# A change to a kernel

A Trainium2 kernel in raw Bass for eight cores. Each change is traced through the code before it is run; then its result is given, and at the end why.

## The inputs

From the reference program:

~~~python
D_MODEL = 1024
BATCH = 8
SEQ = 2048
DEPTH = 1
DEC_BATCH = 128
DEC_SEQ = 8
PAST_LEN = 16384
POOL_WINDOWS = (2, 4, 8, 16)
N_POOL_GROUPS = len(POOL_WINDOWS)
POOL_GROUP = D_MODEL // 8
D_POOL = N_POOL_GROUPS * POOL_GROUP
POOL_BUF = max(POOL_WINDOWS) - 1
HEAD_DIM = 128
D_HGRN = D_MODEL
N_HEADS = D_HGRN // HEAD_DIM
CHUNK = 64
D_FF = ((8 * D_MODEL // 3 + 255) // 256) * 256
D_IN = D_POOL + 4 * D_HGRN + 2 * D_MODEL
ALPHA = (2.0 * DEPTH) ** 0.25
BETA = (8.0 * DEPTH) ** -0.25
LN_EPS = 1e-5
RMS_EPS = 1e-6
def setup_inputs(seed: int = 0) -> dict:
    key = jax.random.key(seed)
    ks = jax.random.split(key, 24)
    nrm = lambda k, shape, s: jax.random.normal(k, shape, jnp.float32) * s
    Dl = DEPTH
    return {
        "x_prompt": nrm(ks[0], (BATCH, SEQ, D_MODEL), 1.0),
        "x_sample": nrm(ks[1], (DEC_BATCH, DEC_SEQ, D_MODEL), 1.0),
        "state_pool": nrm(ks[2], (Dl, DEC_BATCH, POOL_BUF, D_POOL), 1.0),
        "state_hgrn": nrm(ks[3], (Dl, DEC_BATCH, N_HEADS, HEAD_DIM, HEAD_DIM), 0.5),
        "c_prompt": nrm(ks[4], (BATCH, D_MODEL), 1.0),
        "c_sample": nrm(ks[5], (DEC_BATCH, D_MODEL), 1.0),
        "w_ada": nrm(ks[6], (Dl, D_MODEL, 6 * D_MODEL), 0.5 * D_MODEL ** -0.5),
        "b_ada": nrm(ks[7], (Dl, 6 * D_MODEL), 0.01),
        "w_in": nrm(ks[8], (Dl, D_MODEL, D_IN), D_MODEL ** -0.5),
        "w_pool_grp": nrm(ks[9], (Dl, N_POOL_GROUPS, POOL_GROUP, POOL_GROUP), POOL_GROUP ** -0.5),
        "pool_scale": 1.0 + nrm(ks[10], (Dl, D_POOL), 0.1),
        "lb_logits": nrm(ks[11], (Dl + 1, D_HGRN), 0.1),
        "hgrn_norm_w": 1.0 + nrm(ks[12], (Dl, D_HGRN), 0.1),
        "w_a": nrm(ks[13], (Dl, D_POOL, D_MODEL), BETA * D_POOL ** -0.5),
        "w_b": nrm(ks[14], (Dl, D_HGRN, D_MODEL), BETA * D_HGRN ** -0.5),
        "w_out": nrm(ks[15], (Dl, D_MODEL, D_MODEL), BETA * D_MODEL ** -0.5),
        "ln1_g": 1.0 + nrm(ks[16], (Dl, D_MODEL), 0.1),
        "ln1_b": nrm(ks[17], (Dl, D_MODEL), 0.01),
        "w_gate": nrm(ks[18], (Dl, D_MODEL, D_FF), D_MODEL ** -0.5),
        "w_up": nrm(ks[19], (Dl, D_MODEL, D_FF), D_MODEL ** -0.5),
        "w_down": nrm(ks[20], (Dl, D_FF, D_MODEL), BETA * D_FF ** -0.5),
        "ln2_g": 1.0 + nrm(ks[21], (Dl, D_MODEL), 0.1),
        "ln2_b": nrm(ks[22], (Dl, D_MODEL), 0.01),
    }
~~~

## The kernel

This version passes the check below. Parts that the changes do not touch are left out, as marked.

~~~python
import numpy as np
from contextlib import ExitStack
import concourse.bass as bass
import concourse.mybir as mybir
from concourse.bass_utils import run_bass_kernel_spmd
F32 = mybir.dt.float32
BF16 = mybir.dt.bfloat16
I32 = mybir.dt.int32
AF = mybir.ActivationFunctionType
ALU = mybir.AluOpType
ALPHA = 2.0 ** 0.25
LN_EPS = 1e-5
EPS2 = LN_EPS / (ALPHA * ALPHA)
RMS_EPS = 1e-6
NCORE = 8
NT = 2176
NWB = 6
# ... lines 18 to 23 stand in the diff
    dout = lambda n, s: nc.dram_tensor(n, list(s), F32, kind="ExternalOutput").ap()
    d_xT = din("xT", [128, 8, NT])
    d_cT = din("cT", [128, 8, 17])
    d_badaT = din("badaT", [128, 48])
    d_wada = din("wada", [24, 128, 2048])
    d_win = din("win", [18, 128, 2048])
    d_wpg = din("wpg", [128, 512])
    d_wma = din("wma", [8, 128, 1536])
    d_wmb = din("wmb", [8, 128, 2048])
    d_wo = din("wo", [4, 128, 2048])
    d_wgu = din("wgu", [22, 128, 2048])
    d_wd = din("wd", [16, 128, 1408])
    d_small = din("small", [128, 64])
    d_consts = din("consts", [128, NCONS])
    d_spT = din("spT", [128, 4, 16, 15])
    d_shg = din("shg", [16, 8, 128, 128])
    o_yT = dout("yT", [128, 8, NT])
    o_zpp = dout("zpp", [128, 4, 15])
    o_zps = dout("zps", [128, 4, 16, 15])
    o_nhp = dout("nhp", [8, 128, 128])
    o_nhs = dout("nhs", [16, 8, 128, 128])
    d_x1 = nc.dram_tensor("x1s", [128, 8, NT], F32, kind="Internal").ap()
    es = ExitStack()
    with es:
        ARENA_F = 53200
        arena = es.enter_context(nc.sbuf_tensor("arena", [128, ARENA_F], F32))
# ... lines 50 to 59 left out
        v3 = lambda a, n0: a.rearrange("p (a b) -> p a b", a=n0)
# ... lines 61 to 69 left out
        MODT = v3(carve(48 * 17, F32), 48)
# ... lines 71 to 73 left out
        LNC = carve(64, F32)
# ... lines 75 to 81 left out
        UT = v3(carve(8 * NT, BF16), 8)
        HT = UT
# ... lines 84 to 114 left out
        XIN = [v3(carve_at(yhg_off + i * 16384, 4096, F32), 8) for i in range(2)]
# ... lines 116 to 135 left out
        XR = [v3(carve_at(yhg_off, 4096, F32), 8), v3(carve_at(yhg_off + 16384, 4096, F32), 8), v3(carve_at(g_off, 4096, F32), 8)]
        RBQ = [carve_at(x2_off + 12288 + i * 1024, 512, BF16) for i in range(8)]
        TS1 = carve_at(x2_off + 12288 + 8192, 1024, F32)
        late_off = yhg_off + 64 * 1024
        AT, S_off = [], late_off + 12 * 1024
        for u in range(22):
            row = []
            for ti in range(4):
# ... lines 144 to 151 left out
                row.append(carve_at(off, 512, BF16))
            row.append(carve_at(S_off + u * 256, 128, BF16))
            AT.append(row)
# ... lines 155 to 161 left out
        XD = [carve_at(wbf_off, 4096, F32), carve_at(wbf_off + 16384, 4096, F32)]
        XD += [carve_at(yhg_off + i * 16384, 4096 if i < 2 else 1024, F32) for i in range(3)]
        XD = [v3(a, 8) for a in XD]
# ... lines 165 to 178 left out
        mrow8 = lambda pk: MODT[:, pk:pk + 8, 1:17].unsqueeze(3).to_broadcast([128, 8, 16, 8])
        x8 = lambda a: a.rearrange("p k (a b) -> p k a b", a=16)
        units, UI = [], {}
        def unit(kind, i, src, nel):
            UI[(kind, i)] = len(units)
            units.append((src, nel))
# ... lines 185 to 198 left out
        for u in range(22):
            unit("gu", u, d_wgu[u], 2048)
# ... lines 201 to 206 left out
        for w in range(NU):
            sl = w % NSTG if w < wd0 else w % 2
            cnt[sl] = cnt.get(sl, 0) + 1
            stg_slot.append(sl)
            stg_cnt.append(cnt[sl])
            last_in.append(prev.get(sl))
            prev[sl] = w
        wslot = lambda w: WBF[w % NWB] if w < wd0 else WD[w - wd0]
        HJ = [(h, t) for h in range(8) for t in range(5)]
# ... lines 216 to 218 left out
        for i in range(NJ):
            KV0.append(a)
            ST0.append(b)
            SB0.append(c)
            NP.append(d)
# ... lines 224 to 227 left out
        KV0.append(a)
        ST0.append(b)
        SB0.append(c)
        NP.append(d)
        prevP = lambda i: i - 1 if HJ[i][1] else None
        RO, RI, RC = [], {}, []
        def ring(kind, i, sem, v):
            RI[(kind, i)] = len(RO)
            RO.append((kind, i))
            RC.append((sem, v))
# ... lines 238 to 257 left out
        for i in range(24):
            freed[UI[("ada", i)]] = ("mod", i + 1)
        for h in range(8):
            freed[UI[("q", h)]] = ("pg", 5 * h + 5)
            freed[UI[("v", h)]] = ("pv", 5 * h + 5)
        for i in range(2):
            freed[UI[("pool", i)]] = ("z", 10 * (i + 1))
        HQ = [("b", j, ti) for j in range(2) for ti in range(5)] + [("a", j, ti) for j in range(2) for ti in range(5)]
        HQ += [(ab, j, ti) for j in range(2, 7) for ti in range(5) for ab in "ab"]
        HQ += [(ab, 7, ti) for ab in "ba" for ti in range(5)]
        HX = {key: x for x, key in enumerate(HQ)}
        HPAIR = [[(0, 1), (2, 7)][x % 2] for x in range(10)] + [[(0, 1), (2, 3), (4, 5), (6, 7)][x % 4] for x in range(10, 80)]
        for x, (ab, j, ti) in enumerate(HQ):
            freed[UI[("m" + ab, j)]] = ("mg", 2 * x + 2)
        zb = [("z", q) for q in range(8)] + [("h", 0), ("z", 8), ("z", 9), ("z", 10), ("h", 1), ("z", 11), ("z", 12), ("h", 2), ("z", 13)]
        zb += [("z", 14), ("z", 15), ("h", 3), ("z", 16), ("h", 4), ("z", 17), ("h", 5), ("z", 18), ("z", 19)] + [("h", x) for x in range(6, 10)]
        ZB, ypos = [], {zb.index(("z", min(19, y + 4 + y // 10))): y for y in range(13)}
        ypos.update({zb.index(("z", 19)): 13, zb.index(("h", 6)): 14, zb.index(("h", 7)): 16, zb.index(("h", 8)): 17, zb.index(("h", 9)): 19})
        yn = 0
        for k, st in enumerate(zb):
            ZB.append(st)
            while k in ypos and yn <= ypos[k]:
                ZB.append(("y", yn))
                yn += 1
        assert yn == 20
# ... lines 283 to 292 stand in the diff
        FO += [(u, ti) for u in range(4, 22) for ti in range(5)]
        FSET += [f % 4 for f in range(NEARLY, 110)]
        FPREV, before = [], {}
        for f in range(110):
            FPREV.append(before.get(FSET[f]))
            before[FSET[f]] = f
            freed[UI[("gu", FO[f][0])]] = ("ff", 2 * f + 2)
        names = ["cst", "sml", "ctl", "bad", "wpl", "setup", "sct", "wpgc", "co", "mod", "modt", "modx", "cast", "xi0", "xi1", "u", "us",
                 "pf", "pq", "pg", "pv", "ktt", "att", "kv", "po", "rs", "rb",
                 "th", "fa", "qs", "kc", "sg", "os", "vt", "sb", "s0b", "np",
                 "pp", "rr", "rp", "kt", "qd", "qx", "am", "st", "sa", "t1", "nv", "y", "rsc",
                 "q2", "vx", "s0p", "s0l", "s0s", "nps",
                 "z", "zc", "za", "mt", "yp", "ypa", "zs", "zsl0", "zsl1", "zsl2", "zsl3", "zpo", "zso", "dv",
                 "mg", "ta", "tm", "mrg", "out", "xo", "rbq", "lns", "lnv", "lnc", "lnb", "lnm", "lnx", "ht", "xa", "xsp",
                 "xr0", "xr1", "xr2", "ff", "fs", "at", "dn", "xd", "xl0", "xl1", "xl2", "xl3", "xl4", "yl", "yst"]
        names += ["stg%d" % i for i in range(NSTG)]
        s = {n: es.enter_context(nc.semaphore(n)) for n in names}
        LAGS = {0: (3, 6, 4, 7), 1: (1, 3, 2, 4)}
# ... lines 311 to 330 stand in the diff
        def _(e):
            def unit_ready(w):
                e.wait_ge(s["cast"], w + 1)
            def rbank(kind, i):
                idx = RI[(kind, i)]
                if idx >= NRING:
                    sem, v = RC[idx - NRING]
                    e.wait_ge(s[sem], v)
                return PS[idx % NRING]
            def mm8(out, wv, col, act, c0, n, sem, kc=8):
                for k in range(kc):
                    i = e.matmul(out, lhsT=wv[:, k, col:col + 128], rhs=act[:, k, c0:c0 + n], start=k == 0, stop=k == kc - 1)
                i.then_inc(sem, 1)
            def mods(i):
                w = UI[("ada", i)]
                unit_ready(w)
                wv = v3(wslot(w), 8)
                bk = rbank("mod", i)
                for jj in range(2):
                    for k in range(8):
                        m = e.matmul(bk[:, jj * 17:(jj + 1) * 17], lhsT=wv[:, k, jj * 128:(jj + 1) * 128], rhs=SCT[:, k, :], start=k == 0, stop=k == 7)
                m.then_inc(s["mod"], 1)
            def scores(i):
                h, t = HJ[i]
                nt = TILES[t][1] // 128
# ... lines 356 to 361 left out
                for ti in range(nt):
# ... lines 363 to 367 left out
                for ti in range(nt):
# ... lines 369 to 390 left out
            def outs(i):
                h, t = HJ[i]
                nt = TILES[t][1] // 128
# ... lines 394 to 397 left out
                if t < 4:
                    e.wait_ge(s["sb"], SB0[i] + 2)
                    for ti in range(nt):
# ... lines 401 to 414 left out
            def sums(i):
                nt = TILES[HJ[i][1]][1] // 128
# ... lines 417 to 419 left out
                for ti in range(nt):
                    m = e.matmul(PS[4][:, 256 + ti:257 + ti], lhsT=OSQ[:, ti * 128:(ti + 1) * 128], rhs=ONESB[:, 0:1], start=True, stop=True)
                m.then_inc(s["rs"], 1)
            def spread(i):
                h, t = HJ[i]
                nt = TILES[t][1] // 128
                bk = rbank("rb", i)
                e.wait_ge(s["nv"], 15 * (h + 1))
                for ti in range(nt):
# ... lines 429 to 495 left out
                    for ti in range(n // 128):
                        for k in range(8):
                            m = e.matmul(bk[:, ti * 128:(ti + 1) * 128], lhsT=UT[:, k, c0 + ti * 128:c0 + (ti + 1) * 128], rhs=vo[:, k, 0:128], start=k == 0, stop=k == 7)
                    m.then_inc(s["pv"], 1)
                if 0 <= it - 2 < NJ:
                    sums(it - 2)
                if 0 <= it - LAGY < NJ:
                    spread(it - LAGY)
                if i < NJ and t == 4:
                    mods(8 + 2 * h)
                    mods(9 + 2 * h)
                if NJ + 2 <= it < NJ + 2 + NZD:
                    pool_in(it - NJ - 2)
            e.wait_ge(s["modt"], 24)
            for kind, x in ZB:
                if kind == "z" and x >= NZD:
                    pool_in(x)
                elif kind == "y":
                    pool_out(x)
                elif kind == "h":
                    if x == 0:
                        e.wait_ge(s["y"], NJ)
                    half(x)
            e.wait_ge(s["za"], 20)
            e.wait_ge(s["ypa"], 20)
            for x in range(10, 80):
# ... lines 522 to 528 stand in the diff
                    if k == 0 and c:
                        e.wait_ge(s["lnv"], c)
                    for z_ in range(2):
                        e.wait_ge(s["rbq"], 2 * m + 1 + z_)
                        for tt in range(nt):
                            i = e.matmul(PS[4][:, 4 * z_ + tt:4 * z_ + tt + 1], lhsT=ring_[2 * (m % 4) + z_][:, tt * 128:(tt + 1) * 128], rhs=ONESB[:, 0:1], start=k == 0 and z_ == 0 and tt == 0, stop=k == 7 and z_ == 1 and tt == nt - 1)
                    i.then_inc(s["lns"], 1)
                else:
                    e.wait_ge(s["lnc"], c + 1)
                    if c:
                        e.wait_ge(s["lnx"], 4 * c)
                    for z_ in range(2):
                        for tt in range(nt):
                            for q in range(3):
                                i = e.matmul(PS[6 + z_][:, tt * 128:(tt + 1) * 128], lhsT=SPL[:, q, 4 * z_ + tt:4 * z_ + tt + 1].to_broadcast([128, 128]), rhs=IDB, start=q == 0, stop=q == 2)
                        i.then_inc(s["lnb"], 1)
            def gate_up(f):
                u, ti = FO[f]
                c0, n = TILES[ti]
                unit_ready(UI[("gu", u)])
# ... lines 549 to 555 stand in the diff
                mm8(PS[b0 + 1][:, :n], v3(wv[:, 1024:2048], 8), 0, HT, c0, n, s["ff"])
            e.wait_ge(s["mrg"], 40)
# ... lines 558 to 564 stand in the diff
                        e.wait_ge(s["xo"], o - 1)
                    mm8(PS[o % 2][:, :n], v3(wslot(UI[("wo", j // 2)]), 8), (j % 2) * 128, MRG, c0, n, s["out"])
                for part in steps.get(o, []):
                    ln_part(0, part)
                if o == 40:
                    e.wait_ge(s["xo"], 40)
                for f in FSTEP.get(o, []):
                    gate_up(f)
            e.wait_ge(s["lnx"], 20)
            for f in range(NEARLY, 110):
                gate_up(f)
            e.wait_ge(s["at"], 110)
            steps = ln_steps(1, "pair")
            for d in range(max(steps) + 1):
                if d < 40:
                    ti, j = d // 8, d % 8
                    c0, n = TILES[ti]
                    unit_ready(UI[("wd", 2 * j + 1)])
                    if d >= 4:
                        e.wait_ge(s["xd"], d - 3)
                    for kc in range(22):
                        wv = v3(WD[2 * j + kc // 11], 11)
                        i = e.matmul(PS[d % 4][:, :n], lhsT=wv[:, kc % 11, :], rhs=AT[kc][ti], start=kc == 0, stop=kc == 21)
                    i.then_inc(s["dn"], 1)
                for part in steps.get(d, []):
                    ln_part(1, part)
        @block.scalar
        def _(e):
# ... lines 593 to 605 left out
            def copy_kt(i):
                nt = TILES[HJ[i][1]][1] // 128
# ... lines 608 to 611 left out
                e.activation(out=KTT[:, :nt, :], in_=pkb[:, :nt, :], func=AF.Copy).then_inc(s["kc"], 1)
# ... lines 613 to 711 left out
                e.wait_ge(s["yp"], y + 1)
                e.activation(out=YPOOL[:, g, c0:c0 + n], in_=PS[3 + y % 2][:, :n], func=AF.Identity, scale=PSC[:, g:g + 1]).then_inc(s["ypa"], 1)
            def half(x):
                n = TILES[HQ[x][2]][1]
                e.wait_ge(s["mg"], 2 * x + 2)
                if x >= 4:
                    e.wait_ge(s["tm"], x - 3)
                e.activation(out=TA[x % 4][:, :n], in_=PS[HPAIR[x][1]][:, :n], func=AF.Tanh, scale=0.5).then_inc(s["ta"], 1)
            e.wait_ge(s["os"], NJ)
            for k, (kind, x) in enumerate(ZB):
                if kind == "z":
                    pool_evict(x)
                    if x in (2, 4, 6):
                        cast_to(UI[("mb", 0)] + x // 2 - 1)
                elif kind == "y":
                    pool_scale(x)
                else:
                    half(x)
            for x in range(10, 80):
                half(x)
                ab, j, ti = HQ[x]
                if x in (11, 13):
                    cast_to(UI[("ma", 2)] + (x == 13))
                if 2 <= j < 7 and ab == "a" and ti in (1, 3):
                    cast_to(UI[("ma" if ti == 1 else "mb", j + 1)])
                if j == 7 and (ab, ti) in (("b", 2), ("a", 0)):
# ... lines 738 to 749 stand in the diff
                    e.activation(out=ring_[2 * (m % 4) + 1][:, :n], in_=X[:, k, :n], func=AF.Square).then_inc(s["rbq"], 1)
                    return
                e.wait_ge(s["lnx"], 4 * c + k + 1)
                for kk in (2 * k, 2 * k + 1):
                    if which:
                        e.activation(out=X[:, kk, :n], in_=X[:, kk, :n], func=AF.Identity, scale=LG2[:, kk:kk + 1], bias=LB2[:, kk:kk + 1]).then_inc(s["yl"], 1)
                    elif ti < 4:
                        e.activation(out=HT[:, kk, TILES[ti][0]:TILES[ti][0] + n], in_=X[:, kk, :n], func=AF.Identity, scale=GS[:, kk:kk + 1], bias=BS[:, kk:kk + 1]).then_inc(s["ht"], 1)
            def gate(f):
                n = TILES[FO[f][1]][1]
                e.wait_ge(s["ff"], 2 * f + 1)
                if f >= 2:
                    e.wait_ge(s["at"], f - 1)
                e.activation(out=TF[f % 2][:, :n], in_=PS[2 * FSET[f]][:, :n], func=AF.Silu).then_inc(s["fs"], 1)
            e.wait_ge(s["mrg"], 40)
            e.wait_ge(s["modx"], 6)
            steps = ln_steps(0, "act")
            for o in range(51):
                for part in steps.get(o, []):
                    ln_part(0, part)
                if o in (2, 4):
                    cast_to(UI[("gu", o // 2 - 1)])
                if o == 39:
                    cast_to(UI[("gu", 3)])
                if o in (41, 43):
                    cast_to(UI[("gu", o // 2 - 16)])
                for f in FSTEP.get(o, []):
                    gate(f)
            for f in range(NEARLY, 110):
                gate(f)
                if FO[f][1] == 2:
                    u = FO[f][0]
                    cast_to(UI[("gu", u + 4)] if u < 18 else UI[("wd", u - 18)])
            e.wait_ge(s["at"], 110)
# ... lines 784 to 790 left out
        def _(e):
            TT = lambda out, in0, in1, op: e.tensor_tensor(out=out, in0=in0, in1=in1, op=op)
# ... lines 793 to 798 left out
            def seq(i):
                i.then_inc(s["dv"], 1)
                nseq[0] += 1
            def seq_wait():
                e.wait_ge(s["dv"], nseq[0])
            def mods(i):
                e.wait_ge(s["mod"], i + 1)
                TT(MODT[:, 2 * i:2 * i + 2, :], v3(PS[RI[("mod", i)] % NRING][:, 0:34], 2), BADAT[:, 2 * i:2 * i + 2].unsqueeze(2).to_broadcast([128, 2, 17]), ALU.add).then_inc(s["modt"], 1)
            def phase1(t):
                c0, n = TILES[t]
                X = XIN[t % 2]
                e.wait_ge(s["xi%d" % (t % 2)], 16 * (t // 2 + 1))
                if t < 4:
                    for k in range(8):
                        i = TS(UT[:, k, c0:c0 + n], X[:, k, :], mcol(8 + k), mcol(k), ALU.mult, ALU.add)
                    i.then_inc(s["u"], 1)
                else:
                    xs = X[:, :, 0:128]
                    seq(TT(x8(xs), x8(xs), mrow8(8), ALU.mult))
                    seq_wait()
                    TT(x8(UT[:, :, c0:c0 + n]), x8(xs), mrow8(0), ALU.add).then_inc(s["u"], 1)
            def mask(i):
                h, t = HJ[i]
                n = TILES[t][1]
                nt = n // 128
# ... lines 824 to 827 left out
                TT(AM[i % 2][:, :nt, :], v3(PS[3][:, :n], nt), MK.unsqueeze(1).to_broadcast([128, nt, 128]), ALU.mult).then_inc(s["am"], 1)
            def decay(i):
# ... lines 830 to 854 left out
                STT(KT[i % 2][:, :n], FA[i % 2][:, :n], -1.0, RR[:, :n], ALU.add, ALU.mult).then_inc(s["kt"], 1)
                if t == 4:
                    if h:
                        e.wait_ge(s["po"], i - 4)
                    TT(QX, QS[i % 2][:, :n], P[:, :n], ALU.mult).then_inc(s["qx"], 1)
            def states(i):
                h, t = HJ[i]
                if t < 4:
                    e.wait_ge(s["kv"], KV0[i] + 8)
                    for c in range(8):
# ... lines 865 to 871 left out
                        STT(SH[:, c, :], src, PP[i % 2][:, c * 64 + 63:c * 64 + 64], PS[5 + c % 2][:, (c // 2) * 128:(c // 2 + 1) * 128], ALU.mult, ALU.add).then_inc(s["st"], 1)
                        next(root[0], None)
                else:
                    for g in range(4):
                        e.wait_ge(s["kv"], KV0[i] + g + 1)
                        e.wait_ge(s["s0p"], h + 1)
                        STT(S0[:, g * 4:(g + 1) * 4, :], v3(PS[5 + g % 2][:, :], 4), C1[:, h:h + 1], S0[:, g * 4:(g + 1) * 4, :], ALU.mult, ALU.add).then_inc(s["sa"], 1)
# ... lines 879 to 884 left out
            def row_sums(i):
                h, t = HJ[i]
                nt = TILES[t][1] // 128
                e.wait_ge(s["rs"], i + 1)
                TS(RS[h % 2][:, 4 * t:4 * t + nt], PS[4][:, 256:256 + nt], 128.0 * RMS_EPS, None, ALU.add).then_inc(s["rsc"], 1)
            def rsqrt_head(h):
# ... lines 891 to 896 left out
                TS(RY.bitcast(I32), RY.bitcast(I32), -1, 0x5f3759df, ALU.mult, ALU.add).then_inc(nw, 1)
# ... lines 898 to 901 left out
                for _ in range(3):
                    e.wait_ge(nw, v)
                    TT(RT, RY, RY, ALU.mult).then_inc(nw, 1)
                    yield
                    e.wait_ge(nw, v + 1)
                    TT(RT, RT, RH, ALU.mult).then_inc(nw, 1)
                    yield
                    e.wait_ge(nw, v + 2)
                    STT(RY, RT, 1.5, RY, ALU.add, ALU.mult).then_inc(nw, 1)
# ... lines 911 to 918 left out
                TT(RT, RY, B[:, 0, 0:17], ALU.subtract).then_inc(nw, 1)
# ... lines 920 to 923 left out
            def normed(i):
# ... lines 925 to 928 left out
                TT(YHG[:, h, c0:c0 + n], T1[h % 2][:, c0:c0 + n], PS[RI[("rb", i)] % NRING][:, :n], ALU.mult).then_inc(s["y"], 1)
# ... lines 930 to 939 left out
            TT(TMP8, SMALL[:, 4:12], SMALL[:, 12:20], ALU.subtract).then_inc(s["co"], 1)
            e.wait_ge(s["sct"], 2)
            TS(C0, TMP8, 0.25, 0.75, ALU.mult, ALU.add).then_inc(s["co"], 1)
            TS(C1, TMP8, -0.25, 0.25, ALU.mult, ALU.add).then_inc(s["co"], 1)
# ... lines 944 to 948 left out
            TS(MODT[:, 8:16, :], MODT[:, 8:16, :], 1.0, None, ALU.add).then_inc(s["modx"], 1)
# ... lines 950 to 977 left out
            TS(MODT[:, 32:40, :], MODT[:, 32:40, :], 1.0, None, ALU.add).then_inc(s["modx"], 1)
# ... lines 979 to 982 left out
            TT(gcol(GS), gcol(LG1), MODT[:, 32:40, 0:1], ALU.mult).then_inc(s["modx"], 1)
            seq(TT(gcol(BS), gcol(LB1), MODT[:, 32:40, 0:1], ALU.mult))
            seq_wait()
            TT(gcol(BS), gcol(BS), MODT[:, 24:32, 0:1], ALU.add).then_inc(s["modx"], 1)
# ... lines 987 to 993 left out
            def pool_windows(y):
# ... lines 995 to 1001 left out
                for j in range(g + 1):
                    sh = 1 << j
                    if ti == 4:
                        nx = PAS if j % 2 == 0 else PBS
                        seq_wait()
                        if j == 0:
                            e.wait_ge(s["mt"], y)
                        seq(TT(nx[:, :, 2 * sh - 1:24], cur[:, :, 2 * sh - 1:24], cur[:, :, sh - 1:24 - sh], ALU.add))
                    else:
                        nx = PA if j % 2 == 0 else PB
                        seq_wait()
                        if j == 0 and y:
                            e.wait_ge(s["mt"], y)
                        seq(TT(nx[:, 2 * sh - 1:528], cur[:, 2 * sh - 1:528], cur[:, sh - 1:528 - sh], ALU.add))
                    cur = nx
                seq_wait()
# ... lines 1018 to 1023 left out
                if ti == 0:
                    seq(i)
                    seq(TT(T16, cur[:, 16:32], INVC[:, g, :], ALU.mult))
                    seq_wait()
                    i = TT(M[:, 0:16], T16, Z[:, 16:32], ALU.subtract)
                i.then_inc(s["mt"], 1)
            def half(x):
                ab, j, ti = HQ[x]
                c0, n = TILES[ti]
                e.wait_ge(s["ta"], x + 1)
                e.wait_ge(s["mg"], 2 * x + 2)
                out = TB[j][:, c0:c0 + n] if x < 10 else (TC[:, c0:c0 + n] if 70 <= x < 75 else TM[x % 4][:, :n])
                if 10 <= x < 20:
                    if x >= 14:
                        e.wait_ge(s["mrg"], x - 13)
                elif x == 70:
                    e.wait_ge(s["zso"], 64)
                elif x >= 75:
                    e.wait_ge(s["mrg"], 36 if x == 79 else 35)
                elif 20 <= x < 70:
                    e.wait_ge(s["mrg"], 8 + x - 20 if x < 24 else 10 + (x - 24) // 2 + 1)
                STT(out, TA[x % 4][:, :n], 1.0, PS[HPAIR[x][0]][:, :n], ALU.add, ALU.mult).then_inc(s["tm"], 1)
            for kind, x in ZB:
                if kind == "y":
                    continue
                if kind == "z":
                    pool_windows(x)
                else:
                    half(x)
            e.wait_ge(s["mt"], 20)
            for x in range(10, 80):
# ... lines 1055 to 1063 stand in the diff
                    e.wait_ge(s["lns"], 8 * c + 8)
                    seq(TS(mean, PS[4][:, 0:nt], 1.0 / 1024, None, ALU.mult))
                    seq_wait()
                    seq(TT(msq, mean, mean, ALU.mult))
                    seq_wait()
                    STT(var, PS[4][:, 4:4 + nt], 1.0 / 1024, msq, ALU.mult, ALU.subtract).then_inc(s["lnv"], 1)
                    e.wait_ge(s["lnv"], c + 1)
                    seq(TS(var, var, EPS2, None, ALU.add))
                    seq_wait()
                    seq(TS(rstd.bitcast(I32), var.bitcast(I32), 1, None, ALU.arith_shift_right))
                    seq_wait()
                    seq(TS(rstd.bitcast(I32), rstd.bitcast(I32), -1, 0x5f3759df, ALU.mult, ALU.add))
                    seq(TS(hx, var, -0.5, None, ALU.mult))
                    for _ in range(3):
                        seq_wait()
                        seq(TT(msq, rstd, rstd, ALU.mult))
                        seq_wait()
                        seq(TT(msq, msq, hx, ALU.mult))
                        seq_wait()
                        seq(STT(rstd, msq, 1.5, rstd, ALU.add, ALU.mult))
                    seq_wait()
                    V, L = LNC[:, 0:8], LNC[:, 32:40]
                    if c:
                        e.wait_ge(s["lnb"], 2 * c)
                    seq(e.tensor_copy(out=SPL[:, 0, :], in_=V))
                    seq_wait()
                    seq(TT(L, V, SPL[:, 0, :], ALU.subtract))
                    seq_wait()
                    seq(e.tensor_copy(out=SPL[:, 1, :], in_=L))
                    seq_wait()
                    seq(TT(L, L, SPL[:, 1, :], ALU.subtract))
# ... lines 1095 to 1124 stand in the diff
                    t_ = TS1[:, 128 * j:128 * j + 128] if which == 0 else LNTS[:, 0:128]
                    if which and j:
                        e.wait_ge(sem, o)
                    seq(TT(s3(t_), s3(PS[o % (4 if which else 2)][:, 0:128]), mrow(pk + j), ALU.mult))
                    seq_wait()
                    TT(X[:, j, :n], t_, X[:, j, :n], ALU.add).then_inc(sem, 1)
            LNTS = Z32
            e.wait_ge(s["modx"], 6)
            e.wait_ge(s["mrg"], 40)
            def gate_mul(f):
                u, ti = FO[f]
                n = TILES[ti][1]
                e.wait_ge(s["fs"], f + 1)
                e.wait_ge(s["ff"], 2 * f + 2)
                TT(AT[u][ti], TF[f % 2][:, :n], PS[2 * FSET[f] + 1][:, :n], ALU.mult).then_inc(s["at"], 1)
            steps = ln_steps(0, "dve")
            for o in range(51):
                if o < 40:
                    evict(0, o)
                for part in steps.get(o, []):
                    ln_part(0, part)
                for f in FSTEP.get(o, []):
                    gate_mul(f)
            for f in range(NEARLY, 110):
                if FO[f] == (6, 0):
                    e.wait_ge(s["xsp"], 16 * 5)
                gate_mul(f)
            steps = ln_steps(1, "dve")
            for d in range(max(steps) + 1):
                if d < 40:
                    evict(1, d)
                for part in steps.get(d, []):
                    ln_part(1, part)
        @block.gpsimd
        def _(e):
            for i in range(NJ):
# ... lines 1161 to 1173 left out
                    if h:
                        e.wait_ge(s["kv"], KV0[i - 4])
                    e.tensor_tensor(out=VX, in0=VT[i % 3][:, 0, :].unsqueeze(1).to_broadcast([128, 4, 128]), in1=SM4B.unsqueeze(2).to_broadcast([128, 4, 128]), op=ALU.mult).then_inc(s["vx"], 1)
                    e.wait_ge(s["s0b"], h + 1)
                    e.tensor_tensor(out=S0, in0=S0, in1=P3[:, :, 7:8].to_broadcast([128, 16, 128]), op=ALU.mult).then_inc(s["s0p"], 1)
                else:
                    if t < 2:
                        w = UI[("ada", 8 + 2 * h + t)]
                    else:
                        w = UI[("qv"[t - 2], h + 1)] if h < 7 else UI[("pool", t - 2)]
                    sem, v = freed[w - NWB]
                    e.wait_ge(s["stg%d" % stg_slot[w]], 16 * stg_cnt[w])
                    e.wait_ge(s["cast"], w)
                    e.wait_ge(s[sem], v)
                    e.tensor_copy(out=wslot(w), in_=STG[stg_slot[w]]).then_inc(s["cast"], 1)
            e.wait_ge(s["s0s"], 16 * 8)
            for x in range(10, 80):
                ab, j, ti = HQ[x]
                c0, n = TILES[ti]
                if j < 2:
                    e.wait_ge(s["tm"], x + 1)
                    e.tensor_tensor(out=MRG[:, j, c0:c0 + n], in0=TM[x % 4][:, :n], in1=TB[j][:, c0:c0 + n], op=ALU.add).then_inc(s["mrg"], 1)
                elif j == 7:
                    if ab == "a":
                        e.wait_ge(s["tm"], x + 1)
                        e.tensor_tensor(out=MRG[:, j, c0:c0 + n], in0=TM[x % 4][:, :n], in1=TC[:, c0:c0 + n], op=ALU.add).then_inc(s["mrg"], 1)
# ... lines 1200 to 1212 stand in the diff
            issued = [0]
            def load_to(w1):
                while issued[0] <= min(w1, NU - 1):
                    w = issued[0]
                    issued[0] += 1
                    src, nel = units[w]
                    if last_in[w] is not None:
                        e.wait_ge(s["cast"], last_in[w] + 1)
                    e.dma_start(out=STG[stg_slot[w]][:, :nel], in_=src).then_inc(s["stg%d" % stg_slot[w]], 16)
            def load_xin(t):
                c0, n = TILES[t]
                if t >= 2:
                    e.wait_ge(s["u"], t - 1)
                e.dma_start(out=XIN[t % 2][:, :, 0:n], in_=d_xT[:, :, c0:c0 + n]).then_inc(s["xi%d" % (t % 2)], 16)
            def head_out(h):
                e.wait_ge(s["np"], h + 1)
                e.dma_start(out=o_nhp[h], in_=NHP[h % 2]).then_inc(s["nps"], 16)
                e.wait_ge(s["sa"], 4 * h + 4)
                e.dma_start(out=o_nhs[:, h].rearrange("n k v -> k n v"), in_=S0).then_inc(s["s0s"], 16)
            e.dma_start(out=CONS, in_=d_consts).then_inc(s["cst"], 16)
            e.dma_start(out=SMALL, in_=d_small).then_inc(s["sml"], 16)
            e.dma_start(out=CTF, in_=d_cT).then_inc(s["ctl"], 16)
            e.dma_start(out=BADAT, in_=d_badaT).then_inc(s["bad"], 16)
            e.dma_start(out=WPGS, in_=d_wpg).then_inc(s["wpl"], 16)
            load_to(7)
            e.wait_ge(s["wpgc"], 1)
            load_xin(0)
            load_to(UI[("v", 0)])
            load_xin(1)
            load_to(UI[("ada", 9)])
            load_xin(2)
            load_xin(3)
            for h in range(8):
                if h:
                    head_out(h - 1)
                    e.wait_ge(s["s0s"], 16 * h)
                else:
                    load_xin(4)
                e.dma_start(out=S0, in_=d_shg[:, h].rearrange("n k v -> k n v")).then_inc(s["s0l"], 16)
                load_to(UI[("q", h + 2)] if h < 6 else (UI[("pool", 0)] if h == 6 else UI[("ma", 0)]))
            head_out(7)
            load_to(UI[("mb", 1)])
            e.wait_ge(s["s0s"], 16 * 8)
            e.wait_ge(s["zs"], 4)
            for g in range(4):
                e.dma_start(out=ZPS[g][:, :, 1:16], in_=d_spT[:, g]).then_inc(s["zsl%d" % g], 16)
            for g in range(4):
                e.wait_ge(s["za"], 5 * g + 4)
                e.dma_start(out=o_zpp[:, g, :], in_=ZPT[g][:, 0:15]).then_inc(s["zpo"], 16)
                e.wait_ge(s["za"], 5 * g + 5)
                e.dma_start(out=o_zps[:, g], in_=ZPS[g][:, :, 9:24]).then_inc(s["zso"], 16)
# ... lines 1264 to 1291 stand in the diff
                c0, n = TILES[ti]
                e.dma_start(out=XD[ti][:, :, 0:n], in_=d_x1[:, :, c0:c0 + n]).then_inc(s["xl%d" % ti], 16)
            e.wait_ge(s["ff"], 200)
            load_xd(0)
            load_to(UI[("wd", 5)])
            e.wait_ge(s["ff"], 220)
            load_to(UI[("wd", 15)])
            load_xd(1)
            for ti in range(5):
                c0, n = TILES[ti]
                if ti < 3:
                    e.wait_ge(s["dn"], 8 * ti + 8)
                    load_xd(ti + 2)
                e.wait_ge(s["yl"], 8 * ti + 8)
                e.dma_start(out=o_yT[:, :, c0:c0 + n], in_=XD[ti][:, :, 0:n]).then_inc(s["yst"], 16)
            e.wait_ge(s["yst"], 16 * 5)
            e.wait_ge(s["nps"], 16 * 8)
            e.wait_ge(s["s0s"], 16 * 8)
            e.wait_ge(s["zpo"], 64)
            e.wait_ge(s["zso"], 64)
    return nc
def _units(w, kc, ncol):
    Kd, N = w.shape
    assert Kd == kc * 128
    nu = N // ncol
    return np.ascontiguousarray(w.reshape(kc, 128, nu, ncol).transpose(2, 1, 0, 3).reshape(nu, 128, kc * ncol))
_NC_CACHE = {}
def prep_inputs(x_prompt, x_sample, state_pool, state_hgrn, c_prompt, c_sample,
# ... lines 1320 to 1344 left out
    small = np.zeros((128, 64), np.float32)
    small[:, 0:4] = colT(pool_scale, 4)
    small[:, 4:12] = colT(lb_logits[0], 8)
    small[:, 12:20] = colT(lb_logits[1], 8)
    small[:, 20:28] = colT(hgrn_norm_w, 8)
    small[:, 28:36] = colT(ln1_g, 8)
    small[:, 36:44] = colT(ln1_b, 8)
    small[:, 44:52] = colT(ln2_g, 8)
    small[:, 52:60] = colT(ln2_b, 8)
# ... lines 1354 to 1367 left out
    for c in (range(NCORE) if cores is None else cores):
# ... lines 1369 to 1376 left out
        in_maps.append({"xT": xT, "cT": cT, "badaT": badaT, "wada": wada_u, "win": win_u, "wpg": wpg, "wma": wma_u, "wmb": wmb_u,
                        "wo": wo_u, "wgu": wgu_u, "wd": wd_u, "small": small, "consts": consts, "spT": spT, "shg": shg})
# ... lines 1379 to 1408 left out
~~~

## The check

Each version is built for the chip and then run in the instruction-level simulator with its race detector on. The run must end, and the outputs must be finite and agree with the reference within bounds. A version can fail by a data race, a semaphore race, a deadlock, NaN or inf, wrong values, a read of memory that it has not written, or a refusal by the build. The simulator fills memory that was never written with NaN and refuses most reads of bytes that still belong to an earlier tile.

## Change 1, to the kernel above

~~~diff
--- before.py
+++ after.py
@@ -18,6 +18,7 @@
 NSTG = 3
 NCONS = 1104
 TILES = [(0, 512), (512, 512), (1024, 512), (1536, 512), (2048, 128)]
+OT = [[4, 0, 1, 2, 3], [0, 1, 2, 3, 4]]
 def build_nc():
     nc = bass.Bass("TRN2", target_bir_lowering=False)
     din = lambda n, s: nc.dram_tensor(n, list(s), F32, kind="ExternalInput").ap()
@@ -283,10 +284,10 @@
         NZD = 4
         for u in range(4):
             freed[UI[("wo", u)]] = ("out", 40)
-        FO = [(u, ti) for ti in range(2) for u in range(2)] + [(0, 2), (1, 2)]
-        FO += [(u, ti) for u in (2, 3) for ti in range(3)] + [(u, 3) for u in range(4)] + [(u, 4) for u in range(4)]
+        FO = [(u, ti) for ti in range(2) for u in range(2)] + [(0, 4), (1, 4)] + [(u, ti) for ti in range(2) for u in (2, 3)]
+        FO += [(u, 2) for u in range(4)] + [(2, 4), (3, 4)] + [(u, 3) for u in range(4)]
         FSTEP = {}
-        for f, o in enumerate((19, 22, 27, 30, 40, 40, 41, 42, 43, 44, 45, 46, 47, 48, 49, 50)):
+        for f, o in enumerate((27, 30, 35, 38, 40, 40, 40, 41, 42, 43, 44, 45, 46, 47, 48, 48)):
             FSTEP.setdefault(o, []).append(f)
         NEARLY = 16
         FSET = [1] * 4 + [f % 2 for f in range(4, NEARLY)]
@@ -311,20 +312,22 @@
         def ln_steps(which, kind):
             lp, lb, ls, lq = LAGS[which]
             at = {}
-            for ti in range(5):
+            for p, ti in enumerate(OT[which]):
                 if kind == "pair":
                     for k in range(8):
-                        at.setdefault(8 * ti + k + lp, []).append(("pair", ti, k))
-                    at.setdefault(8 * ti + 7 + lb, []).append(("bcast", ti, 0))
+                        at.setdefault(8 * p + k + lp, []).append(("pair", ti, k))
+                    at.setdefault(8 * p + 7 + lb, []).append(("bcast", ti, 0))
                 if kind == "dve":
-                    at.setdefault(8 * ti + 7 + ls, []).append(("small", ti, 0))
+                    at.setdefault(8 * p + 7 + ls, []).append(("small", ti, 0))
                     for q in range(4):
-                        at.setdefault(8 * ti + 7 + lq + q, []).append(("piece", ti, q))
+                        at.setdefault(8 * p + 7 + lq + q, []).append(("piece", ti, q))
+                    if which == 0 and ti == 4:
+                        at.setdefault(8 * p + 14 + lq, []).append(("rows", ti, 0))
                 if kind == "act":
                     for k in range(8):
-                        at.setdefault(8 * ti + k, []).append(("pair", ti, k))
+                        at.setdefault(8 * p + k, []).append(("pair", ti, k))
                     for q in range(4):
-                        at.setdefault(8 * ti + 8 + lq + q, []).append(("piece", ti, q))
+                        at.setdefault(8 * p + 8 + lq + q, []).append(("piece", ti, q))
             return at
         block = es.enter_context(nc.Block())
         @block.tensor
@@ -522,7 +525,7 @@
                 half(x)
             def ln_part(which, part):
                 kind, ti, k = part
-                c, nt = 5 * which + ti, TILES[ti][1] // 128
+                c, nt = 5 * which + OT[which].index(ti), TILES[ti][1] // 128
                 if kind == "pair":
                     m = 8 * c + k
                     ring_ = RBD if which else RBQ
@@ -549,7 +552,7 @@
                 if FPREV[f] is not None:
                     e.wait_ge(s["at"], FPREV[f] + 1)
                 if u < 4:
-                    e.wait_ge(s["ht"], 8 * ti + 8)
+                    e.wait_ge(s["ht"], 8 * OT[0].index(ti) + 8)
                 wv = wslot(UI[("gu", u)])
                 b0 = 2 * FSET[f]
                 mm8(PS[b0][:, :n], v3(wv[:, 0:1024], 8), 0, HT, c0, n, s["ff"])
@@ -558,7 +561,7 @@
             steps = ln_steps(0, "pair")
             for o in range(51):
                 if o < 40:
-                    ti, j = o // 8, o % 8
+                    ti, j = OT[0][o // 8], o % 8
                     c0, n = TILES[ti]
                     unit_ready(UI[("wo", 3)])
                     if o >= 2:
@@ -738,12 +741,13 @@
                     cast_to(UI[("wo", 1 + 2 * (ab == "a"))])
             def ln_part(which, part):
                 kind, ti, k = part
-                c, n = 5 * which + ti, TILES[ti][1]
-                X = XD[ti] if which else XR[ti % 3]
+                p = OT[which].index(ti)
+                c, n = 5 * which + p, TILES[ti][1]
+                X = XD[ti] if which else XR[p % 3]
                 if kind == "pair":
                     m = 8 * c + k
                     ring_ = RBD if which else RBQ
-                    e.wait_ge(s["xd" if which else "xo"], 8 * ti + k + 1)
+                    e.wait_ge(s["xd" if which else "xo"], 8 * p + k + 1)
                     if m >= 4:
                         e.wait_ge(s["lns"], m - 3)
                     e.activation(out=ring_[2 * (m % 4)][:, :n], in_=X[:, k, :n], func=AF.Copy).then_inc(s["rbq"], 1)
@@ -1055,9 +1059,10 @@
                 half(x)
             def ln_part(which, part):
                 kind, ti, q = part
-                c, n = 5 * which + ti, TILES[ti][1]
+                p = OT[which].index(ti)
+                c, n = 5 * which + p, TILES[ti][1]
                 nt = n // 128
-                X = XD[ti] if which else XR[ti % 3]
+                X = XD[ti] if which else XR[p % 3]
                 mean, rstd = LNC[:, 0:nt], LNC[:, 4:4 + nt]
                 msq, var, hx, lo = [LNC[:, 8 + 8 * a_:8 + 8 * a_ + nt] for a_ in range(4)]
                 if kind == "small":
@@ -1095,30 +1100,32 @@
                     seq_wait()
                     e.tensor_copy(out=SPL[:, 2, :], in_=L).then_inc(s["lnc"], 1)
                     return
+                if kind == "rows":
+                    X = X[:, :, 0:128]
+                    T8 = v3(TS1, 8)
+                    e.wait_ge(s["xa"], 8 * p + 8)
+                    seq(TT(x8(T8), x8(X), mrow8(32), ALU.mult))
+                    seq_wait()
+                    TT(x8(HT[:, :, 2048:2176]), x8(T8), mrow8(24), ALU.add).then_inc(s["ht"], 8)
+                    return
                 xs = X[:, 2 * q:2 * q + 2, :n]
                 e.wait_ge(s["lnb"], 2 * c + 2)
                 e.wait_ge(s["rbq"], 16 * c + 16)
                 TT(xs, xs, PS[6][:, :n].unsqueeze(1).to_broadcast([128, 2, n]), ALU.subtract).then_inc(s["lnm"], 1)
                 e.wait_ge(s["lnm"], 4 * c + q + 1)
                 TT(xs, xs, PS[7][:, :n].unsqueeze(1).to_broadcast([128, 2, n]), ALU.mult).then_inc(s["lnx"], 1)
-                if which == 0 and ti == 4 and q == 3:
-                    X = XR[ti % 3][:, :, 0:128]
-                    T8 = v3(TS1, 8)
-                    e.wait_ge(s["xa"], 8 * 5)
-                    seq(TT(x8(T8), x8(X), mrow8(32), ALU.mult))
-                    seq_wait()
-                    TT(x8(HT[:, :, 2048:2176]), x8(T8), mrow8(24), ALU.add).then_inc(s["ht"], 8)
             def evict(which, o):
-                ti, j = o // 8, o % 8
+                p, j = o // 8, o % 8
+                ti = OT[which][p]
                 n = TILES[ti][1]
                 sem, psem, pk = (s["xd"], s["dn"], 40) if which else (s["xo"], s["out"], 16)
-                X = XD[ti] if which else XR[ti % 3]
+                X = XD[ti] if which else XR[p % 3]
                 e.wait_ge(psem, o + 1)
                 if j == 0:
                     if which:
                         e.wait_ge(s["xl%d" % ti], 16)
                     else:
-                        e.wait_ge(s["xr%d" % (ti % 3)], 16 * (ti // 3 + 1))
+                        e.wait_ge(s["xr%d" % (p % 3)], 16 * (p // 3 + 1))
                 if ti < 4:
                     STT(X[:, j, :n], PS[o % (4 if which else 2)][:, :n], mcol(pk + j), X[:, j, :n], ALU.mult, ALU.add).then_inc(sem, 1)
                 else:
@@ -1200,13 +1207,13 @@
                 elif ab == "b":
                     e.wait_ge(s["tm"], x + 1)
                     e.tensor_tensor(out=MRG[:, j, c0:c0 + n], in0=TM[(x - 1) % 4][:, :n], in1=TM[x % 4][:, :n], op=ALU.add).then_inc(s["mrg"], 1)
-            for ti in range(5):
+            for p, ti in enumerate(OT[0]):
                 n = TILES[ti][1]
-                X = XR[ti % 3]
+                X = XR[p % 3]
                 for k in range(8):
-                    e.wait_ge(s["lnx"], 4 * ti + k // 2 + 1)
+                    e.wait_ge(s["lnx"], 4 * p + k // 2 + 1)
                     if ti < 4:
-                        e.wait_ge(s["ht"], 8 * ti + k + 1)
+                        e.wait_ge(s["ht"], 8 * p + k + 1)
                     e.tensor_scalar(out=X[:, k, :n], in0=X[:, k, :n], scalar1=LG1[:, k:k + 1], scalar2=LB1[:, k:k + 1], op0=ALU.mult, op1=ALU.add).then_inc(s["xa"], 1)
         @block.sync
         def _(e):
@@ -1264,28 +1271,28 @@
                 if g < 2:
                     load_to(UI[("mb", 1)] + g)
             load_to(UI[("gu", 1)])
-            def load_xr(ti):
-                c0, n = TILES[ti]
-                e.dma_start(out=XR[ti % 3][:, :, 0:n], in_=d_xT[:, :, c0:c0 + n]).then_inc(s["xr%d" % (ti % 3)], 16)
-            def spill(ti):
-                c0, n = TILES[ti]
-                e.wait_ge(s["xa"], 8 * ti + 8)
-                if ti == 4:
-                    e.wait_ge(s["ht"], 40)
-                e.dma_start(out=d_x1[:, :, c0:c0 + n], in_=XR[ti % 3][:, :, 0:n]).then_inc(s["xsp"], 16)
+            def load_xr(p):
+                c0, n = TILES[OT[0][p]]
+                e.dma_start(out=XR[p % 3][:, :, 0:n], in_=d_xT[:, :, c0:c0 + n]).then_inc(s["xr%d" % (p % 3)], 16)
+            def spill(p):
+                c0, n = TILES[OT[0][p]]
+                e.wait_ge(s["xa"], 8 * p + 8)
+                if OT[0][p] == 4:
+                    e.wait_ge(s["ht"], 8 * p + 8)
+                e.dma_start(out=d_x1[:, :, c0:c0 + n], in_=XR[p % 3][:, :, 0:n]).then_inc(s["xsp"], 16)
             e.wait_ge(s["mg"], 150)
             load_xr(0)
             load_xr(1)
             e.wait_ge(s["mg"], 160)
             load_xr(2)
             load_to(UI[("gu", 4)])
-            for ti in range(5):
-                if ti >= 3:
-                    load_to(UI[("gu", ti + 2)])
-                spill(ti)
-                if ti < 2:
-                    e.wait_ge(s["xsp"], 16 * (ti + 1))
-                    load_xr(ti + 3)
+            for p in range(5):
+                if p >= 3:
+                    load_to(UI[("gu", p + 2)])
+                spill(p)
+                if p < 2:
+                    e.wait_ge(s["xsp"], 16 * (p + 1))
+                    load_xr(p + 3)
             load_to(UI[("wd", 3)])
             e.wait_ge(s["xsp"], 16 * 5)
             def load_xd(ti):
~~~

### Trace

1. Hunks in diff order.
- `OT` is added: LN1 tile order 4,0,1,2,3; LN2 order unchanged.
- `FO`/`FSTEP`: order of the first 20 gate/up units and steps of the first 16; touches `AT`, `FSET`, `ff`, `at`.
- `ln_steps`: positions replace tile numbers; a new `rows` part for tile 4.
- PE: `c` and the `ht` wait use positions; `out` follows `OT[0]`.
- ACT `ln_part`: `XR[p % 3]`, `xo`, `c` by position.
- DVE `ln_part`: same, and the tail-tile modulation moves from piece 3 into `rows`; `evict` uses `p`.
- GpSimd affine, sync `load_xr` and `spill`: by position; `xr`, `xa`, `ht`, `xsp`.

2. XR slots. Positions 0..4 are tiles 4,0,1,2,3 in XR 0,1,2,0,1. `load_xr(3)` follows `e.wait_ge(s["xsp"], 16)`, which follows `spill(0)`. The spill waits `xa >= 8` and, for tile 4, `ht >= 8`, so `rows` has also finished reading XR[0]. Evict at p=3 waits `xr0 >= 32`, at p=4 `xr1 >= 32`; two loads reach each. The slot reuse closes.

3. Steps. `LAGS[0]` is (3,6,4,7). For p=0: PE pairs at 3..10, small at 11, bcast at 13, DVE pieces at 14..17, `rows` at 21. For p=1 the DVE pieces are at 22..25 and ACT pieces at 23..26. For p=4, DVE pieces reach 49 and ACT pieces 50; all fit `range(51)`.

4. Does `rows` deadlock? It waits `xa >= 8`. GpSimd at p=0, ti=4 waits only `lnx` 1..4, from DVE steps 14..17, and skips the `ht` wait. No cycle exists.

5. Can the `ht` increments mix? DVE adds 8 in `rows`; ACT adds 1 per column block of p=1 only after `lnx >= 5`. That `lnx` comes from DVE step 22, behind `rows` at 21. The Trainium skill (VectorE, ScalarE queues) gives DVE as strict FIFO, and the next op normally starts when the pipe empties; the p=1 piece also waits on `lnm` raised by a DVE op behind `rows`. So the 8 precede the first ACT increment, and 16, 24, 32, 40 name tiles 0,1,2,3. GpSimd's `8 * p + k + 1` agrees.

6. Gate order. `FO` begins (0,0),(1,0),(0,1),(1,1),(0,4),(1,4),(2,0),(3,0),(2,1),(3,1),(0..3,2),(2,4),(3,4),(0..3,3): 20 entries, then 90, total 110. f=0 at step 27 needs `ht >= 16`; ACT gives it by step 26. f=2 at 35 needs 24, given at 31..34. f=10 at 44 needs 32, given by 42. f=7 at 41 needs `gu` 3, cast by ACT at 39. f=16 runs after `lnx >= 20` and needs `ht >= 40`, which ACT gives at step 50. No hang appears.

7. `AT[u][4]` is now written at step 40 for u=0,1, in the `S_off` strip. DVE has then evicted all 40 outputs, so MRG has been read. The earlier owners of that strip stand in lines left out; nothing printed contradicts the write.

8. `TS1` is now first used at step 0 instead of 32. DVE has passed `mrg >= 40`, and the neighbouring `RBQ` was already used from step 0. `rows` reuses TS1 after evict on the same engine, with `seq_wait` between its own write and read. Its owners in left-out lines are not visible.

9. PSUM sums with nt=1 at c=0. The pair matmul starts once (`k == 0 and z_ == 0 and tt == 0`) and writes columns 0 and 4 of PS[4]. `small` reads `PS[4][:, 0:nt]` and `PS[4][:, 4:4 + nt]`, that is exactly 0 and 4. This closes.

10. The scratch in `small` at c=0, nt=1. `mean, rstd = LNC[:, 0:nt], LNC[:, 4:4 + nt]` are columns 0 and 4. `msq, var, hx` are columns 8, 16, 24. So of LNC columns 0..7, only 0 and 4 have been written by this routine. Next:
`V, L = LNC[:, 0:8], LNC[:, 32:40]`
`seq(e.tensor_copy(out=SPL[:, 0, :], in_=V))`
This reads all eight columns. Who has written 1,2,3,5,6,7? Before the change c=0 was tile 0 with nt=4, which wrote 0..3 and 4..7 ahead of the first copy; the tail tile with nt=1 came at c=4 and read old but finite values. Now the tail comes first, so those six columns have no printed earlier writer.

11. Could LNC hold something already? `LNC = carve(64, F32)` is its own carve, not a `carve_at` alias, and no printed line writes it outside `small`. A memset in a left-out line is possible, but the former order did not need one and the diff adds none. On the printed code the six columns hold the NaN fill.

12. What the NaN reaches. The copy puts it in `SPL[:, 0, :]`, `TT(L, V, SPL[:, 0, :], ALU.subtract)` puts it in L, and SPL 1 and 2 follow. The bcast takes only `SPL[:, q, 4 * z_ + tt]` with tt < 1, columns 0 and 4, each a separate stationary operand, so the outputs themselves would stay clean. At c=1 nt=4 overwrites all of V. The NaN therefore appears on the way, at DVE step 11 and on every schedule, rather than in an output.

13. LN2: `OT[1]` is natural order, c=5..9, and LNC is full by then. `evict(1, ...)`, `XD[ti]` and `xl%d` keep tile numbers. Nothing changes there.

14. Weighing. Semaphore counts, slots, gate order and the `ht` handover hold. Steps 7 and 8 leave only possible overlaps in unseen carving. The certain fault is step 10: with the 128-row tile first, the eight-column copy of LNC takes six columns never written, and NaN flows through SPL and L. It may be reported as an unwritten read (G) or as NaN in an intermediate. Because unwritten memory is filled with NaN and is then copied and subtracted, NaN on the way is the likelier report. Only a hidden initialisation of LNC would let it pass.

Verdict before the run: it produces NaN or inf (chance of passing: 13 in 100).

### Result

The version read memory that it had not written, or went out of bounds.

~~~text
RuntimeError: Attempt to read data for sbuf tensor arena (id: 6) accessed memory that's partially uninitialized
~~~

## Trying a fix

Step 10 found it: the partially uninitialized read of `arena` is the eight-column copy of `LNC[:, 0:8]` at c=0, set off by `OT[0]` starting with tile 4. A repair must define columns 1-3 and 5-7 first; one clear keeps the copy and the order.

~~~diff
--- before.py
+++ after.py
@@ -1137,4 +1137,6 @@
                     TT(X[:, j, :n], t_, X[:, j, :n], ALU.add).then_inc(sem, 1)
             LNTS = Z32
+            seq(e.memset(LNC[:, 0:8], 0.0))
+            seq_wait()
             e.wait_ge(s["modx"], 6)
             e.wait_ge(s["mrg"], 40)
~~~

The clear runs once on the Vector engine before any `small` part, and its `dv` wait orders it before the writes of `mean` and `rstd`. The eight-column copy then finds every column written, and the broadcast still takes only columns 0 and 4. `seq` keeps the `dv` count in step. The remaining risk is a second fault behind the first: the earlier use of `TS1` or of the `AT` strip, whose former owners are in left-out lines. Chance of passing: 82 in 100.

The patched version passed the check.

The run confirms that with columns 0 to 7 of `LNC` written first the read is accepted and the version passes; it was not run on a chip. The patch cures the fault and gives up no overlap that the code shows. "the broadcast still takes only columns 0 and 4" holds only for the tail tile with nt=1, at c=0 and at c=9: with nt=4 it takes all eight. Nor must a repair define the six columns: narrowing the copy, and the subtractions and copies after it, to written columns is another place, untested.

## Why change 1 failed

The rule comes from the check's terms: a read of bytes never written can fail the version, whether or not the value is used later. Before the change tile 0 came first with nt=4, so `mean` and `rstd` filled all eight columns ahead of the first copy, and tile 4 read old, finite values. By the code a chip's outputs would stay unharmed without the clear (not run), since the broadcast at c=0 passes over the six columns.

The trace in hindsight. The cause was right, but the forecast kind was not: the run stopped on an unwritten read, which step 14 ranked second. Step 10 decided it, with step 11 finding no printed writer.

Step 12 is false in "The copy puts it in `SPL[:, 0, :]`" and in "The NaN therefore appears on the way, at DVE step 11": the read itself was refused, so no NaN was passed on or reported. Step 14 is false in "NaN flows through SPL and L" and in "NaN on the way is the likelier report".

Steps 7, 8 and 11 rested on left-out lines. The patched version keeps the `AT` and `TS1` order of steps 7 and 8 and passes, so the simulator reports no overlap there. The failed run and the pass with the clear together also settle step 11: nothing had filled all eight columns of `LNC` before the copy.

To carry over. When a change makes the shortest tile run first, check each fixed-width read of shared scratch, here `LNC[:, 0:8]`, against the columns that the first trip writes. An earlier full-width trip may have been the only writer of the rest.
